# A change to a kernel

A Trainium2 kernel in Tile. Each change is traced through the code before it is run; then its result is given, and at the end why.

## The inputs

From the reference program:

~~~python
D_MODEL = 1024
BATCH = 1
SEQ = 1024
DEPTH = 2
GRID_W = 64
CTX_LEN = 256
MIX_W = D_MODEL
GROUP_W = MIX_W // 4
D_FF = 4 * D_MODEL
N_ADA = 6
EPS = 1e-6
GN_EPS = 64e-5
CHUNK = 64
S5_P = 16
S5_G = GROUP_W // S5_P
S5_N = 64
RW_HEAD = 64
RW_HEADS = GROUP_W // RW_HEAD
RW_W_RANK = 32
RW_A_RANK = 32
RW_G_RANK = 64
RW_COLS = 3 * GROUP_W + RW_W_RANK + RW_A_RANK + RW_G_RANK
RW_SPLITS = (GROUP_W, 2 * GROUP_W, 3 * GROUP_W, 3 * GROUP_W + RW_W_RANK, 3 * GROUP_W + RW_W_RANK + RW_A_RANK)
RET_HEADS = 4
RET_DK = GROUP_W // RET_HEADS
RET_DV = GROUP_W // RET_HEADS
ROPE_BASE = 10000.0
GLA_HEADS = 4
GLA_DK = 32
GLA_DV = GROUP_W // GLA_HEADS
GLA_QK = GLA_HEADS * GLA_DK
GLA_RANK = 16
GLA_TAU = 16.0
GLA_COLS = 2 * GLA_QK + 2 * GROUP_W + GLA_RANK
GLA_SPLITS = (GLA_QK, 2 * GLA_QK, 2 * GLA_QK + GROUP_W, 2 * GLA_QK + 2 * GROUP_W)
IN_TOTAL = GROUP_W + RW_COLS + 4 * GROUP_W + GLA_COLS
kernel_name = 'hybrid_s5_rwkv7_retnet_gla_dit'
~~~

The reference program's inputs, by name, type and shape:

~~~text
x: float32 [1, 1024, 1024]
c: float32 [1, 1024]
ctx: float32 [1, 256, 1024]
c_ctx: float32 [1024]
ada_w: float32 [2, 1024, 6144]
ada_b: float32 [2, 6144]
norm1_g: float32 [2, 1024]
norm2_g: float32 [2, 1024]
w_in: float32 [2, 1024, 2960]
w_out: float32 [2, 1024, 1024]
s5_lam_re: float32 [2, 2, 16, 64]
s5_lam_im: float32 [2, 2, 16, 64]
s5_log_dt: float32 [2, 2, 16]
s5_b_re: float32 [2, 2, 16, 64, 16]
s5_b_im: float32 [2, 2, 16, 64, 16]
s5_c_re: float32 [2, 2, 16, 16, 64]
s5_c_im: float32 [2, 2, 16, 16, 64]
s5_d: float32 [2, 256]
s5_glu_w: float32 [2, 256, 256]
s5_glu_b: float32 [2, 256]
rw_mu: float32 [2, 896]
rw_w0: float32 [2, 2, 256]
rw_w_up: float32 [2, 2, 32, 256]
rw_a0: float32 [2, 2, 256]
rw_a_up: float32 [2, 2, 32, 256]
rw_g_up: float32 [2, 64, 256]
rw_k_k: float32 [2, 256]
rw_k_a: float32 [2, 256]
rw_r_k: float32 [2, 4, 64]
rw_ln_g: float32 [2, 256]
rw_ln_b: float32 [2, 256]
ret_decay_logit: float32 [2, 2, 4]
ret_ln_g: float32 [2, 256]
gla_a_up: float32 [2, 2, 16, 128]
gla_a_b: float32 [2, 2, 128]
gla_ln_g: float32 [2, 256]
mlp_w1: float32 [2, 1024, 4096]
mlp_w2: float32 [2, 4096, 1024]
final_g: float32 [1024]
~~~

## The kernel

This version passes the check below. Parts that the changes do not touch are left out, as marked.

~~~python
import math
from contextlib import ExitStack
import numpy as np
import concourse.bass as bass
from concourse import mybir
F32 = mybir.dt.float32
F32R = mybir.dt.float32r
I32 = mybir.dt.int32
AF = mybir.ActivationFunctionType
OP = mybir.AluOpType
AX = mybir.AxisListType
PS = bass.MemoryType.PSUM
# ... lines 13 to 15 left out
T = SEQ + CTX
# ... lines 17 to 19 left out
NCH = T // 128
C0 = math.exp(-0.5)
def _consts():
# ... lines 23 to 33 left out
    c["bo2"] = h2
# ... lines 35 to 45 left out
    c["rwb"] = np.concatenate([be, bo], 1)
    c["rwm"] = np.concatenate([inc * be, strict * be, strict * bo, inc * bo,
# ... lines 48 to 50 left out
    c["rst64"] = r
# ... lines 52 to 55 left out
    c["yi0"] = y.reshape(128, 256)
# ... lines 57 to 82 left out
_CO = {}
_o = 0
for _n in _CN:
    _CO[_n] = (_o, _C[_n].shape[1])
# ... lines 87 to 140 left out
class K:
    def __init__(self, ctx, tc, I):
        self.ctx, self.tc, self.nc, self.I = ctx, tc, tc.nc, I
        self.n = 0
        self.pe = Pe(self.nc.tensor)
    def pool(self, name, bufs=1, space=None):
        kw = dict(space=space) if space is not None else {}
        return self.ctx.enter_context(self.tc.tile_pool(name=name, bufs=bufs, **kw))
    def setup(self):
# ... lines 150 to 152 left out
        self.consts(self.const, ("ident", "bones", "ones", "sgn"))
        self.ident = self.c["ident"]
        self.psb = self.pool("psb", 1, PS)
        self.nps = 0
        self.dram = self.pool("dram", 1, bass.MemoryType.DRAM)
    def consts(self, pool, names):
        for n in names:
            o, w = _CO[n]
            x = pool.tile([128, w], F32, name=f"c_{n}")
            self.nc.sync.dma_start(x, self.I["consts"][:, o:o + w])
            self.c[n] = x
    def ps(self, tag="b", bufs=8):
        self.nps += 1
        return self.psb.tile([128, 512], F32, name=f"ps{tag}{self.nps}", tag=tag, bufs=bufs)
    def rsqrt(self, y, x, t, eps, scale=1.0, eng=None):
        nc = self.nc
        v = eng or nc.vector
# ... lines 170 to 178 left out
def rw_mix(k, j, z, zm, mu, omu, lat_only=False):
# ... lines 180 to 184 left out
    def parts(lo, hi):
        p = lo
        while p < hi:
# ... lines 188 to 216 left out
def rw_store(k, st, sm, omu, zrw, j, zt):
# ... lines 218 to 228 left out
        V.tensor_scalar(kk, zm, sm["kk"][:, ti:ti + 1], None, op0=OP.mult)
        A.activation(sq, kk, AF.Square)
        yield
        for c0, c1 in ((0, 512), (512, 1024), (1024, 1280)):
            ps = k.ps()
            k.pe.matmul(ps[:, :c1 - c0], k.c["bones"], sq[:, c0:c1], start=True, stop=True)
            x = st.tile([128, 512], F32, name="kkx", bufs=1)
            t = st.tile([128, 512], F32, name="kkt", bufs=1)
            x, t, y = x[:, :c1 - c0], t[:, :c1 - c0], sq[:, c0:c1]
            V.tensor_scalar(x, ps[:, :c1 - c0], 1e-12, None, op0=OP.add)
            A.activation(t, x, AF.Ln)
            A.activation(y, t, AF.Exp, scale=-0.5)
            V.tensor_tensor(t, y, y, op=OP.mult)
            V.tensor_tensor(t, t, x, op=OP.mult)
            V.tensor_scalar(t, t, -0.5, 1.5, op0=OP.mult, op1=OP.add)
            V.tensor_tensor(y, y, t, op=OP.mult)
            G.tensor_tensor(kk[:, c0:c1], kk[:, c0:c1], y, op=OP.mult)
        S.dma_start(zrw[:, 2 + ti], kk)
    elif j < 6:
        S.dma_start(zrw[:, 9 + ti], zm)
        d4, s4 = (z.rearrange("p (n c t) -> p n c t", c=2, t=64) for z in (zrw[:, ti], zm))
        S.dma_start(d4[:, :, 0], s4[:, :, 1])
        S.dma_start(d4[:, :, 1], s4[:, :, 0])
        vr = st.tile([128, T], F32, name="kk", bufs=1)
        c3 = lambda z: z.rearrange("p (n t) -> p n t", t=64)
        G.tensor_copy(c3(vr), c3(zm)[:, :, ::-1])
        S.dma_start(zrw[:, 11 + ti], vr)
    else:
        A.activation(zm[0:32], zm[0:32], AF.Tanh)
        A.activation(zm[64:128], zm[64:128], AF.Tanh, scale=0.5)
# ... lines 259 to 265 stand in the diff
        self.w = work
        self.need_ctx = need_ctx
        self.out = out
    def setup(self):
        k, nc, w = self.k, self.k.nc, self.w
        k.consts(w, ("rwm", "rwb", "rst64", "bo2", "yi0"))
        sm = self.sm
        t = lambda n, s, **kw: w.tile(s, F32, name=f"rw_{n}", **kw)
        self.w0h = t("w0h", [128, 4])
        nc.vector.tensor_scalar(self.w0h, sm["w0"], 0.5, None, op0=OP.mult)
        self.a0h = t("a0h", [128, 4])
        nc.vector.tensor_scalar(self.a0h, sm["a0"], 0.5, None, op0=OP.mult)
        self.kah = t("kah", [128, 2])
        nc.vector.tensor_scalar(self.kah, sm["ka"], 0.5, None, op0=OP.mult)
        self.RH = {}
        for d in range(2):
            for e in range(2):
                x = t(f"RH{d}{e}", [128, 4, 64])
                self.RH[d, e] = x
                nc.gpsimd.memset(x, 0.0)
# ... lines 286 to 292 stand in the diff
                nc.gpsimd.memset(x, 0.0)
                l.append(x)
        self.dY = k.dram.tile([NCH, 128, 256], F32, name="rw_dY", bufs=1)
        self.seen = set()
        self.nu = 0
    def unit1(self, p, d, pr):
        k, nc, w = self.k, self.k.nc, self.w
        V, A, G, PE = nc.vector, nc.scalar, nc.gpsimd, k.pe
        t = lambda n, s, bufs=2: w.tile(s, F32, name=f"rw_{n}", bufs=bufs)
        tok = slice(p * 128, p * 128 + 128)
        u = dict(p=p, d=d, n=self.nu)
        self.nu += 1
        zin = t("zin", [128, 9, 128], 3)
        if d == 0:
            nc.sync.dma_start(zin, self.zrw[:, 0:9, tok])
        else:
            nc.sync.dma_start(zin[:, 2:9], self.zrw[:, 2:9, tok])
            nc.sync.dma_start(zin[:, 0:2], self.zrw[:, 11:13, tok])
        vs, kk, r, kf, lo = zin[:, 0:2], zin[:, 2:4], zin[:, 4:6], zin[:, 6:8], zin[:, 8]
        def rev(ap):
            return ap[..., ::-1] if d else ap
        def v4(ap):
            return ap.rearrange("p a (c t) -> p a c t", c=2)
        pw, pa = k.ps(), k.ps()
        for ti in range(2):
            cs = slice(d * 256 + ti * 128, d * 256 + ti * 128 + 128)
            PE.matmul(pw[:, ti * 128:ti * 128 + 128], self.wup[0:32, cs], lo[0:32], start=True, stop=True)
            PE.matmul(pa[:, ti * 128:ti * 128 + 128], self.wup[32:64, cs], lo[32:64], start=True, stop=True)
# ... lines 321 to 327 stand in the diff
        ta = t("ta", [128, 2, 128])
        for ti in range(2):
            c = d * 2 + ti
            A.activation(rev(l1[:, ti]), pw[:, ti * 128:ti * 128 + 128], AF.Tanh, bias=self.w0h[:, c:c + 1], scale=0.5)
            A.activation(rev(ta[:, ti]), pa[:, ti * 128:ti * 128 + 128], AF.Tanh, bias=self.a0h[:, c:c + 1], scale=0.5)
        V.tensor_scalar(l1, l1, 1.0, None, op0=OP.add)
        cs = t("cs", [128, 2, 128])
        f = lambda x: x.rearrange("p a t -> p (a t)")
        V.tensor_tensor_scan(f(cs), k.c["rst64"], f(l1), 0.0, op0=OP.mult, op1=OP.add)
        V.tensor_tensor(l1, cs, l1, op=OP.subtract)
        kap = -0.5 * C0
        ec = t("ec", [128, 2, 128])
        A.activation(ec, cs, AF.Exp, scale=kap)
        A.activation(l1, l1, AF.Exp, scale=kap)
        A.activation(cs, cs, AF.Exp, scale=-kap)
        kt, kkt = rev(kf), rev(kk)
        ar = t("ar", [128, 2, 4, 64])
        V.tensor_tensor(ar[:, :, 1:3, :], v4(kkt), v4(l1), op=OP.mult)
        if d == 0:
            V.tensor_tensor(ar[:, :, 0::3, :], v4(r), v4(ec), op=OP.mult)
        else:
            V.tensor_tensor(ar[:, :, 3::-3, :], v4(r), v4(ec[..., ::-1]), op=OP.mult)
        bk = t("bk", [128, 2, 4, 64])
        V.scalar_tensor_tensor(l1, ta, 1.0, kkt, op0=OP.add, op1=OP.mult)
        for ti in range(2):
            V.tensor_scalar(ta[:, ti], ta[:, ti], -1.0, self.kah[:, ti:ti + 1], op0=OP.add, op1=OP.mult)
        V.scalar_tensor_tensor(ta, ta, 1.0, kt, op0=OP.add, op1=OP.mult)
        V.tensor_tensor(bk[:, :, 0::3, :], v4(l1), v4(cs), op=OP.mult)
        V.tensor_tensor(bk[:, :, 1:3, :], v4(ta), v4(cs), op=OP.mult)
        ec = v4(ec)
# ... lines 358 to 364 stand in the diff
                G.tensor_copy(u["dc"][o, hp::2], ec[s, :, c, 63])
                A.copy(u["rr"][o, hp::2], ar[s, :, x, :])
        yield
# ... lines 368 to 378 stand in the diff
        for e in range(2):
            for ti in range(2):
                for hp in range(2):
                    s = slice(hp * 64, hp * 64 + 64)
                    PE.matmul(pss[hp][:, (e * 2 + ti) * 128:(e * 2 + ti) * 128 + 128],
                              bk[s, ti, 2 * e:2 * e + 2, :], ar[s, ti, 2 * e:2 * e + 2, :], start=True, stop=True)
        for hp in range(2):
            for e, (T_, lo_) in enumerate(((TE, 64), (TO, 0))):
                m = k.c["rwm"][:, (2 * d + e) * 128:(2 * d + e) * 128 + 128]
                V.tensor_tensor(T_[:, hp::2, lo_:lo_ + 128],
                                pss[hp][:, e * 256:e * 256 + 256].rearrange("p (a x) -> p a x", a=2),
                                bc(m[:, None, :], [128, 2, 128]), op=OP.mult)
        for e in range(2):
            for ti in range(2):
                PE.transpose(ph[:, e * 256 + ti * 128:e * 256 + ti * 128 + 128], hat[:, ti, e], k.ident)
        A.activation(TE[:, :, 0:64], ph[:, 0:256].rearrange("p (h x) -> p h x", h=4), AF.Copy,
                     scale=k.c["rwb"][:, 0:1])
        A.activation(TO[:, :, 128:192], ph[:, 256:512].rearrange("p (h x) -> p h x", h=4), AF.Copy,
                     scale=k.c["rwb"][:, 1:2])
        yield
        pak, pak2 = k.ps(), k.ps()
        for h in range(4):
            PE.matmul(pak[0:64, h * 64:h * 64 + 64], TE[64:128, h, 128:192], VT[64:128, h], start=True, stop=True)
            PE.matmul(pak2[64:128, h * 64:h * 64 + 64], TO[0:64, h, 0:64], VT[0:64, h], start=True, stop=True)
        V.tensor_copy(R[0:64, :, 0, :], pak[0:64, 0:256].rearrange("p (h x) -> p h x", h=4))
        A.copy(R[64:128, :, 0, :], pak2[64:128, 0:256].rearrange("p (h x) -> p h x", h=4))
        pr["us"].append(u)
        yield
    def inv(self, pr):
        k, nc, w = self.k, self.k.nc, self.w
        S = k.dram.tile([8, 4, 32, 32], F32, name="rw_S", bufs=2)
        for b in range(4):
            T_, lo = (pr["TE"], 128) if b < 2 else (pr["TO"], 0)
# ... lines 412 to 418 stand in the diff
        tmp = w.tile([128, 256], F32, name="rw_tmp", bufs=1)
        eng = nc.gpsimd
        eng.tensor_copy(Yv.rearrange("p i t -> p (i t)"), k.c["yi0"])
        for s in range(31):
            n, m = 31 - s, s // 4 + 1
            o = tmp[:, 0:m * n].rearrange("p (i t) -> p i t", i=m)
            eng.tensor_tensor(o, bc(Yv[:, 0:m, s:s + 1], [128, m, n]), bc(B[:, s:s + 1, s + 1:32], [128, m, n]), op=OP.mult)
            eng.tensor_tensor(Yv[:, 0:m, s + 1:32], Yv[:, 0:m, s + 1:32], o, op=OP.add)
# ... lines 427 to 433 stand in the diff
            u["DT"] = DT[:, 4 * u["d"]:4 * u["d"] + 4]
    def unit2(self, u, act):
        k, nc, w = self.k, self.k.nc, self.w
        V, A, G, PE = nc.vector, nc.scalar, nc.gpsimd, k.pe
        t = lambda n, s, bufs=2: w.tile(s, F32, name=f"rw_{n}", bufs=bufs)
        TE, TO, R, DT, VT, rr_, dc = (u[x] for x in ("TE", "TO", "R", "DT", "VT", "rr", "dc"))
        AO, EL = self.AO[u["n"] % 2], self.EL[u["n"] % 2]
        A.copy(EL[64:128, 0, :, 0:64], VT[64:128])
        A.copy(EL[0:64, 1, :, 64:128], VT[0:64])
        A.copy(AO[0:32, :, 32:64], TE[0:32, :, 160:192])
        A.copy(AO[64:96, :, 96:128], TO[64:96, :, 32:64])
        Rf = R.rearrange("p h a x -> p h (a x)")
        p1 = k.ps()
        for h in range(4):
            PE.matmul(p1[:, h * 128:h * 128 + 128], DT[:, h], Rf[:, h], start=True, stop=True)
        z1 = t("z1", [128, 4, 128], 1)
        A.copy(z1, p1.rearrange("p (h x) -> p h x", h=4))
        yield
        p2 = k.ps()
        for h in range(4):
            PE.matmul(p2[:, h * 128:h * 128 + 128], AO[:, h], z1[:, h], start=True, stop=True)
        V.tensor_tensor(Rf, Rf, p2.rearrange("p (h x) -> p h x", h=4), op=OP.add)
        yield
        p3 = k.ps()
        for h in range(4):
            PE.matmul(p3[:, h * 128:h * 128 + 128], DT[:, h], Rf[:, h], start=True, stop=True)
        p34 = p3.rearrange("p (h a x) -> p h a x", h=4, a=2)
        A.copy(EL[0:64, 0].rearrange("p h (a x) -> p h a x", a=2), p34[0:64])
        V.tensor_copy(EL[64:128, 1].rearrange("p h (a x) -> p h a x", a=2)[:, :, ::-1, :], p34[64:128])
        yield
        pe, po = k.ps(), k.ps()
        ES = t("ES", [128, 2, 4, 128], 2)
        for h in range(4):
            PE.matmul(pe[:, h * 128:h * 128 + 128], EL[:, 0, h], TE[:, h, 0:128], start=True, stop=True)
        for h in range(4):
            PE.matmul(po[:, h * 128:h * 128 + 128], EL[:, 1, h], TO[:, h, 64:192], start=True, stop=True)
        pe4 = pe.rearrange("p (h x) -> p h x", h=4)
        po4 = po.rearrange("p (h x) -> p h x", h=4)
        for e, p4, s, c in ((0, pe4, slice(64, 128), 64), (1, po4, slice(0, 64), 0)):
            cd, cr = slice(64 - c, 128 - c), slice(c, c + 64)
            for h in range(4):
                V.scalar_tensor_tensor(ES[s, e, h, cd], k.ident[s, c:c + 64], dc[s, h:h + 1], p4[s, h, cd], op0=OP.mult, op1=OP.add)
            V.tensor_tensor(ES[s, e, :, cr], p4[s, :, cr], rr_[s], op=OP.add)
        A.copy(ES[0:64, 0], pe4[0:64])
        A.copy(ES[64:128, 1], po4[64:128])
        u["ES"] = ES
        yield
        yield from self.chain(u, act)
# ... lines 482 to 490 left out
            for h in range(4):
                PE.matmul(py[:, h * 64:h * 64 + 64], ES[:, e, h], RHi[:, h], start=True, stop=True)
            y3 = py[:, 0:256].rearrange("p (h v) -> p h v", h=4)
            st = slice(0, 64) if e == 0 else slice(64, 128)
            ys = slice(64, 128) if e == 0 else slice(0, 64)
            yt = slice(0, 64) if e == d else slice(64, 128)
            V.tensor_copy(RHn[st], y3[st])
            if need:
                A.copy(Y[yt], py[ys, 0:256])
            yield
        if need:
            if p in self.seen:
                act.append([self.finish(p, Y), 0])
            else:
                nc.sync.dma_start(self.dY[p], Y)
                self.seen.add(p)
    def finish(self, p, Y):
        k, nc, w = self.k, self.k.nc, self.w
        V, A, G, PE = nc.vector, nc.scalar, nc.gpsimd, k.pe
        t = lambda n, s, bufs=1: w.tile(s, F32, name=f"rw_{n}", bufs=bufs)
        fin = t("fin", [128, 7, 128])
        nc.sync.dma_start(fin, self.zrw[:, 4:11, p * 128:p * 128 + 128])
        Y2 = t("Y2", [128, 256], 2)
        nc.sync.dma_start(Y2, self.dY[p])
        r, kf, lo, v = fin[:, 0:2], fin[:, 2:4], fin[:, 4], fin[:, 5:7]
        for ti in range(2):
            V.scalar_tensor_tensor(r[:, ti], r[:, ti], self.sm["rk"][:, ti:ti + 1], kf[:, ti], op0=OP.mult, op1=OP.mult)
        V.tensor_tensor(Y, Y, Y2, op=OP.add)
        y = Y.rearrange("p (h v) -> p h v", h=4)
        m = t("gm", [128, 4])
        V.tensor_reduce(m, y, axis=AX.X, op=OP.add)
        V.tensor_scalar(m, m, 1.0 / 64, None, op0=OP.mult)
        V.tensor_tensor(y, y, bc(m[:, :, None], [128, 4, 64]), op=OP.subtract)
        q = t("gq", [128, 4, 64])
        A.activation(q, y, AF.Square)
        s, rs, tt = t("gs", [128, 4]), t("grs", [128, 4]), t("gtt", [128, 4])
        V.tensor_reduce(s, q, axis=AX.X, op=OP.add)
        V.tensor_scalar(s, s, 1.0 / 64, 64e-5, op0=OP.mult, op1=OP.add)
        rsqrt_small(k, rs, s, tt)
        V.tensor_tensor(y, y, bc(rs[:, :, None], [128, 4, 64]), op=OP.mult)
        G.tensor_tensor(y, y, self.lng.rearrange("p (h v) -> p h v", h=4), op=OP.mult)
        G.tensor_tensor(y, y, self.lnb.rearrange("p (h v) -> p h v", h=4), op=OP.add)
        yield 1
        pb, pg = k.ps(), k.ps()
        for ti in range(2):
            PE.transpose(pb[:, ti * 128:ti * 128 + 128], v[:, ti], k.ident)
        for ti in range(2):
            PE.matmul(pb[:, 256 + 2 * ti:258 + 2 * ti], r[:, ti], k.c["bo2"], start=True, stop=True)
        PE.matmul(pg[:, 0:256], lo[64:128], self.wup[64:128, 0:256], start=True, stop=True)
        db = t("gdb", [128, 4])
        V.tensor_copy(db, pb[:, 256:260])
        V.tensor_tensor(q, pb[:, 0:256].rearrange("p (h v) -> p h v", h=4), bc(db[:, :, None], [128, 4, 64]), op=OP.mult)
        V.tensor_tensor(y, y, q, op=OP.add)
        V.tensor_tensor(q, y, pg[:, 0:256].rearrange("p (h v) -> p h v", h=4), op=OP.mult)
        yield 2
        po = k.ps()
        for ti in range(2):
            PE.transpose(po[:, ti * 128:ti * 128 + 128], q[:, 2 * ti:2 * ti + 2, :].rearrange("p h v -> p (h v)"), k.ident)
# ... lines 549 to 562 stand in the diff
            r += 1
            for a in list(act):
                if a[1] > 0:
                    a[1] -= 1
                    continue
                try:
                    a[1] = next(a[0]) or 0
                except StopIteration:
                    act.remove(a)
                yield
            for pr in pairs:
                if len(pr["us"]) == 2 and "DT" not in pr["us"][0]:
                    pr["us"].sort(key=lambda u: u["d"])
                    self.inv(pr)
def rr(gens, width=9):
    gens = [[g, 0] for g in gens]
    act = []
    while gens or act:
        while gens and len(act) < width:
            act.append(gens.pop(0))
        for a in list(act):
            if a[1] > 0:
                a[1] -= 1
                continue
            try:
                a[1] = next(a[0]) or 0
            except StopIteration:
                act.remove(a)
            else:
                yield
def rsqrt_small(k, y, x, t, eng=None):
    v = eng or k.nc.vector
    v.tensor_single_scalar(t.bitcast(I32), x.bitcast(I32), 1, op=OP.arith_shift_right)
    v.tensor_scalar(y.bitcast(I32), t.bitcast(I32), -1.0, 1597463007.0, op0=OP.mult, op1=OP.add)
    v.tensor_scalar(x, x, -0.5, None, op0=OP.mult)
    for _ in range(3):
        v.tensor_tensor(t, y, y, op=OP.mult)
        v.tensor_tensor(t, t, x, op=OP.mult)
        v.scalar_tensor_tensor(y, t, 1.5, y, op0=OP.add, op1=OP.mult)
def head_norm_gate(k, w, pre, py, g, lngh, out, p):
    nc = k.nc
    V, A, G, PE = nc.vector, nc.scalar, nc.gpsimd, k.pe
    t = lambda n, s, bufs=2: w.tile(s, F32, name=f"{pre}_{n}", bufs=bufs)
    y3 = py[:, 0:256].rearrange("p (h v) -> p h v", h=4)
    q = t("nq", [128, 4, 64])
    A.activation(q, y3, AF.Square)
    s, rs, tt = t("ns", [128, 4]), t("nrs", [128, 4]), t("ntt", [128, 4])
    V.tensor_reduce(s, q, axis=AX.X, op=OP.add)
    V.tensor_scalar(s, s, 1.0 / 64, 1e-6, op0=OP.mult, op1=OP.add)
    rsqrt_small(k, rs, s, tt)
    th = t("nth", [128, 256])
    A.activation(th, g, AF.Tanh, scale=0.5)
    V.scalar_tensor_tensor(th, th, 1.0, g, op0=OP.add, op1=OP.mult)
    G.tensor_tensor(th, th, lngh, op=OP.mult)
    V.tensor_tensor(q, y3, bc(rs[:, :, None], [128, 4, 64]), op=OP.mult)
    V.tensor_tensor(q, q, th.rearrange("p (h v) -> p h v", h=4), op=OP.mult)
    yield 3
    po = k.ps()
    for ti in range(2):
        PE.transpose(po[:, ti * 128:ti * 128 + 128], q[:, 2 * ti:2 * ti + 2, :].rearrange("p h v -> p (h v)"), k.ident)
    out(p, po)
    yield
BORD = [1, 0] + list(range(NCH - 1, 1, -1))
class Gla:
    def __init__(self, k, q, kf, alo, vg, aup, gab, lngh, work, need_ctx, out):
        self.k, self.q, self.kf, self.alo, self.vg = k, q, kf, alo, vg
        self.aup, self.gab, self.lngh = aup, gab, lngh
        self.w, self.need_ctx, self.out = work, need_ctx, out
    def t(self, n, s, bufs=1):
        return self.w.tile(s, F32, name=f"gl_{n}", bufs=bufs)
    def load(self, name, src, bufs=2):
        x = self.t(name, [src.shape[0], src.shape[1]], bufs)
        self.k.nc.sync.dma_start(x, src)
        return x
    def update(self, d, n, p, kh, v):
        k, nc, t = self.k, self.k.nc, self.t
        pk = k.ps()
        k.pe.transpose(pk[:, 0:128], kh, k.ident)
        kt = t("kt", [128, 128], 2)
        nc.scalar.copy(kt, pk[:, 0:128])
        yield
        pu = k.ps()
        for h in range(4):
            k.pe.matmul(pu[32 * h:32 * h + 32, 0:64], kt[:, 32 * h:32 * h + 32], v[:, 64 * h:64 * h + 64], start=True, stop=True)
        x = t(f"sc{d}", [128, 64], NCH if d else 3)
        if n == 0:
            nc.vector.tensor_copy(x, pu[:, 0:64])
        else:
            nc.vector.scalar_tensor_tensor(x, self.sn[d][n - 1], self.dec[:, d, p:p + 1], pu[:, 0:64], op0=OP.mult, op1=OP.add)
        self.sn[d].append(x)
    def expand(self, d, sc):
        x = self.t(f"sx{d}", [128, 4, 64], 1)
        self.k.nc.vector.tensor_tensor(x, bc(sc[:, None, :], [128, 4, 64]), bc(self.k.c["bo4"][:, :, None], [128, 4, 64]),
                                       op=OP.mult)
        return x.rearrange("p h v -> p (h v)")
    def chunk(self, p):
        k, nc, t = self.k, self.k.nc, self.t
        V, A, G, PE = nc.vector, nc.scalar, nc.gpsimd, k.pe
        si = 1.0 / 16
        tk = slice(p * 128, p * 128 + 128)
        need = p >= 2 or self.need_ctx
        kf = self.load("kf", self.kf[:, tk], 3)
        v = self.load("v", self.vg[tk, 0:256], 3)
        bf, P, I = self.bf[:, tk], self.pb[:, p, 0:128], self.pb[:, p, 1:129]
        kh = t("kh", [128, 128], 2)
        G.tensor_tensor(kh, bc(bf[:, 127:128], [128, 128]), bf, op=OP.subtract)
        A.activation(kh, kh, AF.Exp, scale=si)
        G.tensor_tensor(kh, kh, kf, op=OP.mult)
        if need:
            q, g = self.load("q", self.q[:, tk]), self.load("g", self.vg[tk, 256:512])
            L = t("L", [128, 2, 8, 128], 2)
            for lv, h in enumerate((64, 32, 16, 8, 4, 2, 1)):
                v4 = lambda x: x.rearrange("p (n a t) -> p n a t", a=2, t=h)
                b_, i_, p_ = v4(bf), v4(I), v4(P)
                sh = [128, 64 // h, h]
                ab, ai = bc(b_[:, :, 0, h - 1:h], sh), bc(i_[:, :, 0, h - 1:h], sh)
                EK, EQ = v4(L[:, 0, lv]), v4(L[:, 1, lv])
                if h > 1:
                    G.tensor_tensor(EK[:, :, 0], ab, b_[:, :, 0], op=OP.subtract)
                    G.tensor_tensor(EK[:, :, 1], p_[:, :, 1], ai, op=OP.subtract)
                G.tensor_tensor(EQ[:, :, 0], ai, p_[:, :, 0], op=OP.subtract)
                G.tensor_tensor(EQ[:, :, 1], b_[:, :, 1], ab, op=OP.subtract)
            A.activation(L[:, 0, 0:6], L[:, 0, 0:6], AF.Exp, scale=si)
            A.activation(L[:, 1, 0:7], L[:, 1, 0:7], AF.Exp, scale=si)
            V.tensor_tensor(L[:, 0, 0:6], L[:, 0, 0:6], bc(kf[:, None, :], [128, 6, 128]), op=OP.mult)
            V.tensor_tensor(L[:, 1, 0:7], L[:, 1, 0:7], bc(q[:, None, :], [128, 7, 128]), op=OP.mult)
            A.copy(L[:, 1, 7], q)
            qf, qb = t("qf", [128, 128], 2), t("qb", [128, 128], 2)
            A.activation(qf, bf, AF.Exp, scale=si)
            G.tensor_tensor(qf, qf, q, op=OP.mult)
            G.tensor_tensor(qb, bc(I[:, 127:128], [128, 128]), P, op=OP.subtract)
            A.activation(qb, qb, AF.Exp, scale=si)
            G.tensor_tensor(qb, qb, q, op=OP.mult)
        yield
        if p < NCH - 1:
            yield from self.update(0, p, p, kh, v)
# ... lines 699 to 715 left out
                    c = 128 + (lv - 2) * 32
                    PE.matmul(ps[32 * j:32 * j + 32, c:c + 32], L[hs, 0, lv, js], L[hs, 1, lv, js], start=True, stop=True)
            for j in range(4):
                js = slice(32 * j, 32 * j + 32)
                PE.matmul(ps[32 * j:32 * j + 32, 256:320].rearrange("p (l t) -> p l t", l=2), kf[hs, js],
                          L[hs, 1, 6:8, js], start=True, stop=True)
            A.copy(AT[:, h], ps[:, 0:128])
            V.tensor_tensor(BM[:, h], ps[:, 128:320].rearrange("p (l t) -> p l t", l=6),
                            k.c["glm"].rearrange("p (l t) -> p l t", l=6), op=OP.mult)
            if h % 2:
                yield
        AD = t("AD", [128, 4, 32], 2)
        V.tensor_reduce(AD, BM.rearrange("p h l t -> p h t l"), axis=AX.X, op=OP.add)
        for j in range(4):
            js = slice(32 * j, 32 * j + 32)
            G.tensor_copy(AT[js, :, js], AD[js])
        n = BORD.index(p)
        xs = [(qf, self.expand(0, self.sn[0][p - 1]))] if p else []
        xs += [(qb, self.expand(1, self.sn[1][n - 1]))] if n else []
        yield
        py = k.ps()
        for j, (a, x) in enumerate(xs):
            PE.matmul(py[:, 0:256], a, x, start=j == 0, stop=False, skip_group_check=True)
        for h in range(4):
            PE.matmul(py[:, 64 * h:64 * h + 64], AT[:, h], v[:, 64 * h:64 * h + 64],
                      start=not xs and h == 0, stop=h == 3, skip_group_check=True)
        yield from head_norm_gate(k, self.w, "gl", py, g, self.lngh, self.out, p)
    def back(self, n):
        k, nc, t = self.k, self.k.nc, self.t
        p = BORD[n]
        tk = slice(p * 128, p * 128 + 128)
        kf = self.load("kf", self.kf[:, tk], 3)
        v = self.load("v", self.vg[tk, 0:256], 3)
        kh = t("kh", [128, 128], 2)
        nc.scalar.activation(kh, self.pb[:, p, 0:128], AF.Exp, scale=1.0 / 16)
        nc.gpsimd.tensor_tensor(kh, kh, kf, op=OP.mult)
        yield
        yield from self.update(1, n, p, kh, v)
        yield
    def run(self):
        k, nc, t = self.k, self.k.nc, self.t
        V, A, G, PE = nc.vector, nc.scalar, nc.gpsimd, k.pe
        k.consts(self.w, ("glm", "rst128", "bo4"))
        self.bf, self.pb = t("bf", [128, T]), t("pb", [128, NCH, 129])
        V.memset(self.pb[:, :, 0], 0.0)
        for c0, c1 in ((0, 256), (256, 768), (768, 1280)):
            n = c1 - c0
            x = t("L", [128, 2, 8, 128], 2).rearrange("p a b t -> p (a b t)")
            alo = x[0:16, 1024:1024 + n]
            nc.sync.dma_start(alo, self.alo[:, c0:c1])
            for d in range(2):
                ps = k.ps()
                PE.matmul(ps[:, :n], self.aup[:, d * 128:d * 128 + 128], alo, start=True, stop=True)
                e, l = x[:, 512 * d:512 * d + n], x[:, 1536:1536 + n]
                A.activation(e, ps[:, :n], AF.Abs, bias=self.gab[:, d:d + 1])
                A.activation(e, e, AF.Exp, scale=-1.0)
                A.activation(e, e, AF.Ln, bias=1.0)
                V.tensor_scalar(l, ps[:, :n], self.gab[:, d:d + 1], 0.0, op0=OP.add, op1=OP.min)
                V.tensor_tensor(l, l, e, op=OP.subtract)
                for p in range(c0 // 128, c1 // 128):
                    o = self.bf[:, p * 128:p * 128 + 128] if d == 0 else self.pb[:, p, 1:129]
                    V.tensor_tensor_scan(o, k.c["rst128"], l[:, p * 128 - c0:p * 128 - c0 + 128], 0.0,
                                         op0=OP.mult, op1=OP.add)
                yield
        self.dec = t("dec", [128, 2, NCH])
# ... lines 781 to 784 left out
        yield from rr([self.back(n) for n in range(NCH - 1)], 2)
        yield from rr([self.chunk(p) for p in range(NCH)], 2)
# ... lines 787 to 836 left out
class Ret:
# ... lines 838 to 840 left out
    def t(self, n, s, bufs=1):
        return self.w.tile(s, F32, name=f"rt_{n}", bufs=bufs)
    def load(self, name, p, c0, c1, bufs=2):
        x = self.t(name, [128, c1 - c0], bufs)
        self.k.nc.sync.dma_start(x, self.z[p * 128:p * 128 + 128, c0:c1])
        return x
# ... lines 847 to 865 left out
    def back(self, n):
        p = BORD[n]
        kk, v = self.load("kb", p, 256, 512), self.load("v", p, 512, 768, 3)
# ... lines 869 to 871 left out
    def chunk(self, p):
# ... lines 873 to 875 left out
        kk, v = self.load("kb", p, 256, 512), self.load("v", p, 512, 768, 3)
        if need:
            q, g = self.load("q", p, 0, 256), self.load("g", p, 768, 1024)
        if p < NCH - 1:
# ... lines 880 to 903 left out
        py = k.ps()
# ... lines 905 to 917 left out
    def run(self):
        k, nc, t, w = self.k, self.k.nc, self.t, self.w
        V, A, G, PE = nc.vector, nc.scalar, nc.gpsimd, k.pe
        k.consts(w, ("rtf", "rtb", "rmf", "rmb", "rtok"))
# ... lines 922 to 939 left out
        k.consts(w, ("rtq",))
# ... lines 941 to 947 left out
        self.sb = [[t(f"S{d}{n}", [128, 2, 128]) for n in range(NCH if d else 3)] for d in range(2)]
# ... lines 949 to 951 left out
        yield from rr([self.back(n) for n in range(NCH - 1)], 2)
        yield from rr([self.chunk(p) for p in range(NCH)], 2)
class S5:
# ... lines 955 to 965 left out
    def params(self):
# ... lines 967 to 982 left out
        s1, sh, th = t("s1"), t("sh"), t("th")
        A.activation(s1, y, AF.Sin)
        A.activation(sh, y, AF.Sin, scale=0.5)
        A.activation(th, x, AF.Tanh, scale=0.5)
# ... lines 987 to 993 left out
        V.scalar_tensor_tensor(re, e1, 1.0, th, op0=OP.add, op1=OP.mult)
# ... lines 995 to 1053 left out
        for d0 in range(0, 32, 4):
# ... lines 1055 to 1080 left out
            gq = (d0 % 16) // 4
            if gq == 0:
                pl = k.ps()
            for j in range(4):
                dg = d0 + j
                PE.matmul(pl[32 * j:32 * j + 32, gq * 128:gq * 128 + 128], bb[:, dg:dg + 2, :].rearrange("p g q -> p (g q)"),
                          (CA[:, j, 0:8] if d == 0 else CA[:, j, 1:9]).rearrange("p a q -> p (a q)"), start=True, stop=True)
            if gq == 3:
# ... lines 1089 to 1100 left out
    def table(self, d, g0):
# ... lines 1102 to 1113 left out
        while a < 160:
# ... lines 1115 to 1244 left out
class Net:
    def __init__(self, k, I, out):
        self.k, self.I, self.out = k, I, out
# ... lines 1248 to 1272 left out
    def cond(self):
# ... lines 1274 to 1276 left out
        nc.sync.dma_start(cc, self.I["cond"])
# ... lines 1278 to 1281 left out
    def ada(self, i, q, pool, bufs=2):
# ... lines 1283 to 1285 left out
        for kt in range(8):
            for j in range(4):
                if j % 2 == 0:
# ... lines 1289 to 1291 left out
                    nc.sync.dma_start(w, self.I["ada_w"][i, kt * 128:kt * 128 + 128, c:c + 1024])
# ... lines 1293 to 1361 left out
    def layer(self, i):
        k, nc, I = self.k, self.k.nc, self.I
# ... lines 1364 to 1371 left out
        if i == 0:
            self.xd = [I["xT"][:, c0:c1].rearrange("(k p) t -> p k t", p=128) for c0, c1 in BLK]
# ... lines 1374 to 1384 left out
        run(rr(ng))
# ... lines 1386 to 1389 left out
        z = self.z = {n: k.dram.tile(s, F32, name=f"z_{n}{i}") for n, s in
                      (("rw", [128, RW_ROWS, T]), ("u", [128, 16, 160]), ("gq", [128, T]), ("gk", [128, T]), ("ga", [16, T]),
# ... lines 1392 to 1397 left out
        rw = Rwkv(k, z["rw"], sm, self.load(w, "rw_up", I["rwup"][i]), self.brow(w, "rw_lng", I["rw_ln_g"][i]),
                  self.brow(w, "rw_lnb", I["rw_ln_b"][i]), w, not last, self.mixout(w, "rw", 2))
# ... lines 1400 to 1419 left out
                e = nc.gpsimd if kt % 2 else nc.vector
                e.tensor_tensor(mix[b][1][:, kt], r[:, :n], mix[b][0][:, kt].bitcast(F32), op=OP.subtract)
        g2 = self.modg(sm["n2"], mod[:, 32:40])
        norms = {}
        self.wout(i, mix, ob[:1])
        h = mix
        for b in ob:
            n = BLK[b][1] - BLK[b][0]
            norms[b] = self.norm(self.x[b], n, g2, mod[:, 24:32], 1 if b == 0 else 0, h[b][0], h[b][1], npool)
        self.wout(i, mix, ob[1:], norms[ob[0]])
        for b in ob[1:]:
            run(norms[b])
        npool.release()
        hid = self.pool(tag + "hid", "left")
        gens = [(self.mlp(i, h, hid, ob), 815)]
        if not last:
            gens.append((chain([self.ada(i + 1, q, hid, 2) for q in range(3)]), 20))
        merge(k, gens)
        hid.release()
        mp.release()
        if not last:
            self.xd = []
            xs = k.dram.tile([128, 8, T], F32, name="xs")
            for b, (c0, c1) in enumerate(BLK):
                nc.sync.dma_start(xs[:, :, c0:c1], self.x[b])
                self.xd.append(xs[:, :, c0:c1])
    def load(self, pool, name, src):
        x = pool.tile(list(src.shape), F32, name=name)
        self.k.nc.sync.dma_start(x, src)
        return x
    def mixout(self, pool, name, kt):
        nc = self.k.nc
        def f(p, po):
            o = pool.tile([128, 256], F32, name=f"{name}_mix", bufs=2)
            nc.scalar.copy(o, po[:, 0:256])
            nc.scalar.dma_start(self.z["mix"][:, kt:kt + 2, p * 128:p * 128 + 128], o.rearrange("p (a t) -> p a t", a=2))
        return f
    def s5_params(self, i, w):
        self.s5 = S5(self.k, self.sm[i], self.load(w, "s5bc", self.I["s5bc"][i]), None, w)
        yield from self.s5.params()
    def s5_all(self, i, adas):
        k = self.k
        w = self.pool(f"L{i}s5p", "right")
        gens = [(self.s5_params(i, w), 75)]
        if adas:
            gens.append((chain([self.ada(i, q, w, 4) for q in adas]), 15))
        yield from merged(k, gens)
        w.release()
        while not self.uready:
            yield 2000
        yield from self.s5_run(i)
    def s5_run(self, i):
        k, nc = self.k, self.k.nc
        s5 = self.s5
        s5.u = self.z["u"]
        w1 = self.pool(f"L{i}s5a", "right")
        yield from s5.run(w1)
        w1.release()
        w1 = self.pool(f"L{i}s5b", "right")
        gw = self.load(w1, "s5gw", self.I["s5_glu_w"][i].rearrange("(a p) c -> p a c", p=128))
        def out(j, o):
            m = w1.tile([128, 160, 8], F32, name="s5_mix", bufs=2)
            nc.scalar.activation(m, o.rearrange("p s c -> p c s"), AF.Copy, scale=0.25)
            nc.scalar.dma_start(self.z["mix"][:, j], m.rearrange("p c s -> p (c s)"))
        yield from s5.glu(w1, gw, out)
        w1.release()
    def ret_run(self, i, last):
        k, nc, I = self.k, self.k.nc, self.I
        w = self.pool(f"L{i}rt", "right")
        dl = w.tile([128, 8], F32, name="rt_dl")
        nc.sync.dma_start(dl, I["ret_dl"][i][None, :].to_broadcast([128, 8]))
        g = Ret(k, self.z["ret"], dl, self.brow(w, "rt_lng", I["ret_ln_g"][i], 0.5), w, not last,
# ... lines 1492 to 1494 left out
    def gla_run(self, i, last):
        k, nc, I, z = self.k, self.k.nc, self.I, self.z
        w = self.pool(f"L{i}gl", "right")
        yield from Gla(k, z["gq"], z["gk"], z["ga"], z["gvg"], self.load(w, "gl_aup", I["gaup"][i]), self.sm[i]["gab"],
                       self.brow(w, "gl_lng", I["gla_ln_g"][i], 0.5), w, not last, self.mixout(w, "gl", 6)).run()
# ... lines 1500 to 1517 left out
    def proj(self, i, h, wp, last):
        k, nc, I, sm, z = self.k, self.k.nc, self.I, self.sm[i], self.z
        V, A, G = nc.vector, nc.scalar, nc.gpsimd
        W = I["w_in"][i]
        st = self.pool(f"L{i}st1", "left")
        k.consts(st, ("cos", "sin"))
        allc, latc = list(range(2, NCH)) + [0, 1], list(range(2, NCH))
# ... lines 1525 to 1581 left out
        yield from self.fm(h, wt, 0, LATB if last else BORDER, gqk(z["gq"], 1.0))
# ... lines 1583 to 1586 left out
        al = st.tile([128, NCH, 16], F32, name="al")
# ... lines 1588 to 1592 left out
        for p in range(0, NCH, 4):
            n = min(4, NCH - p)
# ... lines 1595 to 1600 left out
    def wout(self, i, mix, bs, side=iter(())):
        k, nc, mod = self.k, self.k.nc, self.mod[i]
        for c in range(0, 1024, 256):
            if not bs:
                break
            wt = self.wcols(self.wpo, self.I["w_out"][i], c, 256)
# ... lines 1607 to 1619 left out
    def mlp(self, i, h, hid, ob):
        k, nc, I = self.k, self.k.nc, self.I
# ... lines 1622 to 1633 left out
        for f in range(0, DFF, 256):
            wt = self.wcols(self.wpo, I["mlp_w1"][i], f, 256)
            w2 = [self.split(self.wpo, I["mlp_w2"][i, f + j * 128:f + j * 128 + 128, :][:, None, :], 1, 1024) for j in range(2)]
# ... lines 1637 to 1654 left out
        while pend:
            second(*pend.pop(0))
    def run(self):
        k, nc, I = self.k, self.k.nc, self.I
        self.sm, self.mod = [], []
        ns = sum(c for _, c in SMALL)
        for i in range(DEPTH):
            x = k.const.tile([128, ns], F32, name=f"small{i}")
            nc.sync.dma_start(x, I["small"][i])
# ... lines 1664 to 1670 left out
        nc.sync.dma_start(fg, I["fg"])
# ... lines 1672 to 1696 left out
def merged(k, gens):
    act = [[0.0, t, g] for g, t in gens]
    while act:
# ... lines 1700 to 1711 left out
def body(ctx, tc, I, out):
    k = K(ctx, tc, I)
    k.setup()
    ctx.enter_context(tc.manual_schedule(engines={mybir.EngineType.PE}))
    Net(k, I, out).run()
def lay(inp):
# ... lines 1718 to 1720 left out
    return {
        "xT": np.ascontiguousarray(np.concatenate([np.asarray(inp["ctx"])[0], np.asarray(inp["x"])[0]], 0).T),
        "cond": np.ascontiguousarray(c.reshape(128, 16)),
        "consts": CONSTS, "small": st(lay_small), "rwup": st(lay_rwup), "s5bc": st(lay_s5),
# ... lines 1725 to 1729 left out
def kernel(**inputs):
# ... lines 1731 to 1734 left out
    arrays, I = {}, {}
    for n, a in lay(inputs).items():
        arrays[f"in_{n}_dram"] = a
        I[n] = nc.dram_tensor(f"in_{n}_dram", a.shape, F32, kind="ExternalInput").ap()
    out = nc.dram_tensor("out_0_dram", (D, SEQ), F32, kind="ExternalOutput").ap()
    with _tile.TileContext(nc, schedule_with_timeline_sim=True) as tc, ExitStack() as ctx:
        body(ctx, tc, I, out)
    r = _run(nc, [arrays], core_ids=[0])
    return np.ascontiguousarray(np.asarray(r.results[0]["out_0_dram"]).T)[None]
~~~

## The check

Each version is built for the chip and then run in the instruction-level simulator with its race detector on. The run must end, and the outputs must be finite and agree with the reference within bounds. A version can fail by a data race, a semaphore race, a deadlock, NaN or inf, wrong values, a read of memory that it has not written, or a refusal by the build. The simulator fills memory that was never written with NaN and refuses most reads of bytes that still belong to an earlier tile. Tile gives a tile its slot at its first write; tiles of one tag take their slots in the order in which the code first writes them, while other ready work may be reordered; a deadlock over slots is found when the kernel is built.

## Change 1, to the kernel above

~~~diff
--- before.py
+++ after.py
@@ -259,7 +259,7 @@
         V.tensor_scalar(zm[64:128], zm[64:128], 0.5, 0.5, op0=OP.mult, op1=OP.add)
         S.dma_start(zrw[:, 8], zm)
 class Rwkv:
-    R, OFF = 7, 4
+    R, LAT, NP = 4, 8, 2
     def __init__(self, k, zrw, sm, wup, lng, lnb, work, need_ctx, out):
         self.k, self.zrw = k, zrw
         self.sm, self.wup, self.lng, self.lnb = sm, wup, lng, lnb
@@ -286,7 +286,7 @@
                 a = 0 if e == 0 else 64
                 nc.gpsimd.tensor_copy(x[a:a + 64], bc(k.ident[a:a + 64, None, a:a + 64], [64, 4, 64]))
         self.DT, self.AO, self.EL = [], [], []
-        for l, n, name, s in ((self.DT, 2, "DT", [128, 8, 128]), (self.AO, 2, "AO", [128, 4, 128]),
+        for l, n, name, s in ((self.DT, self.NP, "DT", [128, 8, 128]), (self.AO, 2, "AO", [128, 4, 128]),
                               (self.EL, 2, "EL", [128, 2, 4, 128])):
             for j in range(n):
                 x = t(f"{name}{j}", s)
@@ -321,7 +321,7 @@
         pv = k.ps()
         for ti in range(2):
             PE.transpose(pv[:, ti * 128:ti * 128 + 128], vs[:, ti], k.ident)
-        u["VT"] = VT = t("VT", [128, 4, 64], self.nb1)
+        u["VT"] = VT = t("VT", [128, 4, 64], 2 * self.NP)
         A.copy(VT, pv[:, 0:256].rearrange("p (h v) -> p h v", h=4))
         yield
         l1 = t("l1", [128, 2, 128])
@@ -358,7 +358,7 @@
         hat = t("hat", [128, 2, 2, 128], 1)
         V.tensor_tensor(hat, bk.rearrange("p a (c s) t -> p a c (s t)", c=2), bc(ec[:, :, :, 63:64], [128, 2, 2, 128]),
                         op=OP.mult)
-        u["dc"], u["rr"] = t("dc", [128, 4], self.nb1), t("rr", [128, 4, 64], self.nb1)
+        u["dc"], u["rr"] = t("dc", [128, 4], 2 * self.NP), t("rr", [128, 4, 64], 2 * self.NP)
         for hp in range(2):
             s = slice(hp * 64, hp * 64 + 64)
             for o, c, x in ((slice(64, 128), 0, 0), (slice(0, 64), 1, 3)):
@@ -368,11 +368,11 @@
         ph, pv = k.ps(), k.ps()
         for ti in range(2):
             PE.transpose(pv[:, ti * 128:ti * 128 + 128], ar[:, ti, 1:3, :].rearrange("p c t -> p (c t)"), k.ident)
-        u["R"] = R = t("R", [128, 4, 2, 64], self.nb1)
+        u["R"] = R = t("R", [128, 4, 2, 64], 2 * self.NP)
         A.copy(R[:, :, 1, :], pv[:, 0:256].rearrange("p (h x) -> p h x", h=4))
         for n in ("TE", "TO"):
             if n not in pr:
-                pr[n] = t(n, [128, 2, 4, 192], self.nb1 // 2)
+                pr[n] = t(n, [128, 2, 4, 192], self.NP)
             u[n] = pr[n][:, d]
         TE, TO = u["TE"], u["TO"]
         pss = [k.ps(), k.ps()]
@@ -412,7 +412,7 @@
             c = lo + 32 * (b % 2)
             nc.sync.dma_start(S[:, b].rearrange("x s t -> s x t"),
                               T_[32 * b:32 * b + 32].rearrange("p n h c -> p (n h) c")[:, :, c:c + 32])
-        B = w.tile([128, 32, 32], F32, name="rw_B", bufs=1)
+        B = w.tile([128, 32, 32], F32, name="rw_B", bufs=2)
         src = S.rearrange("x b s t -> (x b) (s t)")
         nc.sync.dma_start(B.rearrange("p s t -> p (s t)"), src[None].to_broadcast([4, 32, 1024]))
         Yv = w.tile([128, 8, 32], F32, name="rw_Yv", bufs=1)
@@ -427,7 +427,7 @@
         S2 = k.dram.tile([8, 4, 8, 4, 32], F32, name="rw_S2", bufs=2)
         for j in range(4):
             nc.sync.dma_start(S2[:, :, :, j].rearrange("x b i t -> (x b) i t"), Yv[32 * j:32 * j + 32])
-        DT = self.DT[pr["n"] % 2]
+        DT = self.DT[pr["n"] % self.NP]
         for b in range(4):
             nc.sync.dma_start(DT[32 * b:32 * b + 32, :, 32 * b:32 * b + 32], S2[:, b].rearrange("x i j t -> (i j) x t"))
         for u in pr["us"]:
@@ -549,14 +549,14 @@
         self.out(p, po)
         yield
     def run(self):
-        R, OFF = self.R, self.OFF
-        self.nb1 = 4
+        R, LAT = self.R, self.LAT
         order = [(p, (1 - p) if p < 2 else (11 - p)) for p in range(NCH)]
         pairs, act, r = [], [], 0
-        while act or r < R * (NCH + 1):
+        while act or r <= R * (NCH - 1) + LAT:
+            b, q = divmod(r - LAT, R)
+            if q == 0 and 0 <= b < NCH:
+                act += [[self.unit2(u, act), 0] for u in pairs[b]["us"]]
             b, q = divmod(r, R)
-            if q == OFF and 0 < b <= NCH:
-                act += [[self.unit2(u, act), 0] for u in pairs[b - 1]["us"]]
             if q == 0 and b < NCH:
                 pairs.append(dict(n=b, us=[]))
                 act += [[self.unit1(order[b][d], d, pairs[b]), 0] for d in range(2)]
~~~

### Trace

1. The diff, in order.
 - Class constants: `R, OFF = 7, 4` becomes `R, LAT, NP = 4, 8, 2`.
 - `self.DT` gets `self.NP` entries, which is 2 as before.
 - `VT`, `dc`, `rr`, `R` get `2 * self.NP` = 4 slots, where `nb1` was 4. `TE` and `TO` get `self.NP` = 2, where `nb1 // 2` was 2.
 - `rw_B` goes from 1 slot to 2, 32*32*4 = 4096 bytes more per partition.
 - The `DT` index becomes `% self.NP`, still modulo 2.
 - `run`: a pair starts every 4 rounds, and `unit2` of pair b starts at round 4b+8, appended before that round's `unit1`.

2. Spans of the generators. `unit1` has yields after `VT`, after `rr`, after the two `A.activation(T...)` lines, and after `pr["us"].append(u)`. Pair b therefore runs its segments in rounds 4b, 4b+1, 4b+2, 4b+3. `inv` follows in round 4b+3. `unit2` runs p1 at 4b+8, p2 at 4b+9, p3 at 4b+10, and pe/po at 4b+11. `u["DT"]` is set at 4b+3, before its use. For the last pair, b=9, `unit2` starts at round 44; the condition `r <= 4*9 + 8` lets r=44 run, so no pair is dropped.

3. Does `DT` still suffice with 2 entries? `inv` of pair b+2 writes it at 4b+11, and pair b reads it at 4b+8 and 4b+10. The readers come first in code order and Tile tracks that dependence, so it closes. `AO` and `EL` alternate by `n % 2`, one entry per direction; the next pair's copies are at 4b+12, after pe/po at 4b+11. Closed. `rw_B` is filled wholly by one DMA before the multiplies; a second slot only relaxes waits. The whole SBUF total cannot be formed from the printed lines.

4. `VT`, 4 slots = two pairs. Pair b+2 writes at round 4b+8, and pair b last reads `VT` in `A.copy(EL...)` at 4b+8. `unit2` was appended first, so the reader is first. Closed. `R`: pair b+2 writes at 4b+10, and pair b's last read is the p3 matmul at 4b+10, again ahead in `act`. Closed.

5. `dc` and `rr`: pair b+2 writes at 4b+9, but pair b reads them at 4b+11. The write is coded before the reads that must free its slot. Under the old constants `unit2` began at 7b+11, so pe/po fell at 7b+14 and the next write at 7b+15; the inversion is new. Does it deadlock by itself? The writers are GpSimd and ScalarE, whose work can be reordered; PE follows code order through `manual_schedule`. Nothing on PE between 4b+9 and 4b+11 reads `dc` or `rr`. Alone, it only delays.

6. `TE` and `TO`, 2 slots. Pair b+2 first writes them in its third segment, round 4b+10. Pair b reads them in the pe and po matmuls at 4b+11. So the mask multiplies `V.tensor_tensor(T_[:, hp::2, ...], pss[hp]...)` and the two copies out of `ph` must wait until pe/po of both directions of pair b have run. Until then `pss[0]`, `pss[1]` and `ph` of d=0 and of d=1 stay occupied: 6 PSUM tiles. `pv` is freed by the `R` copy, which step 4 shows unblocked.

7. Can PE reach pe in that state? `ps()` has 8 slots of one 2 KiB bank, the whole PSUM of 8 banks per partition as the Trainium skill's PSUM page gives it. With 6 held, 2 remain; pe and po of d=0 fit, are drained into `ES`, and d=1 follows. So this alone closes, provided that nobody else holds 2 tiles at that point.

8. Who might hold two? `finish` allocates `gq` with `bufs=1`. When are two finishes open at once? Order is (0,1), (1,0), then (b, 11-b). At b=1 both p=1 and p=0 were seen at b=0, so with `need_ctx` (layer 0, `not last`) both directions append a finish. `unit2` of pair 1 starts at round 12, pe/po at 15, the chain's two printed yields at 16 and 17, the append at 18. Call the finishes A and B.

9. Both finishes run segment 1 in round 19. `yield 1` puts segment 2 in round 21, and `yield 2` puts segment 3 in round 24. A's `q` is last read by the `po` transposes of round 24. B's `A.activation(q, y, AF.Square)` needs the one `gq` slot, so it waits for those transposes. B's `fin` only waits for A's segment 2 matmuls, which precede B's on PE, so B's `pb` and `pg` are written in round 21. Their readers `V.tensor_tensor(q, pb...)` and `V.tensor_tensor(q, y, pg...)` write B's `q`, thus B's `pb` and `pg` stay held until round 24's PE work: 2 slots.

10. Overlap. Round 22 is 4*5+2: `unit1` of pair 5 in its third segment. Its `TE`/`TO` need pair 3's slots, since pairs 3 and 4 hold both. Pair 3's pe/po are in round 4*3+11 = 23. PE order is therefore:
 - round 21: A's pb, pg, then B's pb, pg (2 kept);
 - round 22: p3 of pair 3 (drained to `EL`), then pair 5's d=0 and d=1: pv, pss, pss, ph each (6 kept);
 - round 23: pe of pair 3, needing a ninth slot;
 - round 24: A's `po` transposes.

11. Close the cycle. Pair 3's pe waits for a PSUM slot. Six slots wait for `TE`/`TO` of pair 3, whose release needs pe and po. Two wait for `gq`, whose release needs A's transposes, which stand behind pe on PE. Nothing else frees a slot; tiles of the other merged generators can only take more. The old timing does not form the cycle because `TE` was then written two rounds after pe/po of the pair two earlier.

12. Does the finding depend on the left-out head of `chain`? The printed loop has one yield per step. One more yield would move B's hold to rounds 22 through 25, which still spans round 23. Larger shifts are not visible.

13. Weighing. No unwritten read or unordered access appears; Tile orders every reuse of a slot. The deciding fault is the slot cycle in layer 0 at pair 5: eight PSUM tiles held, pe of pair 3 blocked, and PE held to code order. The forecast is a deadlock found at build.

Verdict before the run: it deadlocks (chance of passing: 10 in 100).

### Result

The version deadlocked.

~~~text
DeadlockException: Deadlock detected!
Tile rw_gq_7317 (needed by I-7318, InstActivation from kernel.py::525) is waiting for a slot of tag 'rw_gq' (without tag= or offset=, a tile's tag is its name) of pool 'L0rw' (bufs=1); all of that tag's slots are held by rw_gq_7284.
Tile rw_dc_7638 (needed by I-7640, InstTensorCopy from kernel.py::365) is waiting for a slot of tag 'rw_dc' (without tag= or offset=, a tile's tag is its name) of pool 'L0rw' (bufs=4); all of that tag's slots are held by rw_dc_6432, rw_dc_6468, rw_dc_7008, rw_dc_7044.
Tile rw_rr_7639 (needed by I-7641, InstTensorCopy from kernel.py::366) is waiting for a slot of tag 'rw_rr' (without tag= or offset=, a tile's tag is its name) of pool 'L0rw' (bufs=4); all of that tag's slots are held by rw_rr_6433, rw_rr_6469, rw_rr_7009, rw_rr_7045.
Tile rw_fin_11085 (needed by I-11086, InstDMACopy from kernel.py::512) is waiting for a slot of tag 'rw_fin' (without tag= or offset=, a tile's tag is its name) of pool 'L0rw' (bufs=1); all of that tag's slots are held by rw_fin_11052.
Tile rw_TE_7718 (needed by I-7738, InstActivation from kernel.py::394) is waiting for a slot of tag 'rw_TE' (without tag= or offset=, a tile's tag is its name) of pool 'L0rw' (bufs=2); all of that tag's slots are held by rw_TE_6534, rw_TE_7074.
Tile rw_zin_8944 (needed by I-8945, InstDMACopy from kernel.py::309) is waiting for a slot of tag 'rw_zin' (without tag= or offset=, a tile's tag is its name) of pool 'L0rw' (bufs=3); all of that tag's slots are held by rw_zin_8104, rw_zin_8117, rw_zin_8931.
Tile psb367_7804 (needed by I-7805, InstMatmult from kernel.py::140) is waiting for a slot of tag 'b' of pool 'psb' (bufs=8); all of that tag's slots are held by psb349_7588, psb350_7589, psb357_7712, psb359_7720, psb360_7721, psb363_7778, psb365_7784, psb366_7785.
[cut]
~~~

## Trying a fix

Steps 6 to 11 found it: `rw_TE_7718` lacks one of 2 slots, `rw_gq_7317` its single one, and `psb367_7804` finds all 8 held. Step 5's inversion is `rw_dc_7638` and `rw_rr_7639`. `LAT` must put pe/po before those rewrites; 6 does so without more slots. The message is cut.

~~~diff
--- before.py
+++ after.py
@@ -260,5 +260,5 @@
         S.dma_start(zrw[:, 8], zm)
 class Rwkv:
-    R, LAT, NP = 4, 8, 2
+    R, LAT, NP = 4, 6, 2
     def __init__(self, k, zrw, sm, wup, lng, lnb, work, need_ctx, out):
         self.k, self.zrw = k, zrw
~~~

Pair b now reads `dc`, `rr`, `TE` and `TO` at round 4b+9. Pair b+2 writes `dc` and `rr` later in that round, because `unit2` stands earlier in `act`, and `TE` at 4b+10. `DT` is set at 4b+3, used from 4b+6, and round 42 still starts the last pair. B's finish still keeps two PSUM tiles, so left-out `Y` slots, merged generators and the larger `rw_B` remain risks, though six tiles no longer wait on pe. Chance of passing: 77 in 100.

The patched version passed the check.

The run confirms that `LAT` = 6, with no added slots, removes the deadlock in this build; on a chip it was not run. The patch cures the fault for the check. "`LAT` must put pe/po before those rewrites" is too strong: a larger `NP` would also move the reuse. Given up are two of five rounds between setting `DT` and p1. Whether two finishes still overlap a blocked reader at the new timing rests on left-out lines of `chain`; `gq` keeps one slot.

## Why change 1 failed

The rule comes from the code, the message and the terms of the check: tag `b` has 8 slots, PE keeps code order through `manual_schedule`, and a tile takes its slot at its first write. When all 8 slots are held, at least one must be freed without work that stands on PE behind the tile that asks for a slot. The earlier version was protected by `R, OFF = 7, 4`: pe/po in 7b+14, the `TE`/`TO` write in 7b+16. With `R, LAT = 4, 8` the write by pair b+2 stands in 4b+10, ahead of pe/po in 4b+11.

On a chip. The build stops while the instructions are being ordered, so no program exists and nothing reaches a chip.

The trace in hindsight. The forecast was right, by the right cause. Steps 6 and 9 and the order of the rounds in step 10 decided it, and the held list confirms six `unit1` tiles plus two.

Step 10 is false in "pe of pair 3, needing a ninth slot". Ids are given in code order, and `pe, po` and `ES` would take 7804 to 7806, making the first matmul 7807; the message has I-7805 directly after `psb367_7804`, so a lone tile is asked for. Step 11 repeats it in "Pair 3's pe waits for a PSUM slot". Which work owns psb367 is not printed, but pe still stands behind it on PE.

Steps 8 and 12 rested on the left-out head of `chain`; the held `gq` settles that two finishes overlapped the blocked pair. Pair 5 by number is likely, not named. The patched version passed with `gq` still at one slot, so that slot alone does not close a cycle at the new timing.

To carry over. When a software pipeline's start interval is shortened, compare for each tag the round in which the pair that reuses pair b's slots first writes (pair b+2 both for 2 slots with one tile per pair and for 4 slots with two) with the round of pair b's last read, then count the PSUM tiles held by every blocked reader, single-slot tags such as `gq` included, against the tiles that code-ordered PE needs next.
